# A change to a kernel

A Trainium2 kernel in raw Bass. Each change is traced through the code before it is run; then its result is given, and at the end why.

## The inputs

From the reference program:

~~~python
D_MODEL = 1024
BATCH = 1
SEQ = 256
DEPTH = 2
N_MIXERS = 3
D_FF = 2816
N_SUB = 3
EPS = 1e-6
A_HEADS = 8
A_DK = D_MODEL // A_HEADS
A_DV = D_MODEL // A_HEADS
A_CHUNK = 64
B_HEADS = 8
B_DH = D_MODEL // (2 * B_HEADS)
B_ROT = B_DH // 4
ROPE_THETA = 500000.0
Q_BLOCK = 128
C_WIDTH = 3
N_A = (DEPTH + 2) // N_MIXERS
N_B = (DEPTH + 1) // N_MIXERS
N_C = DEPTH // N_MIXERS
HEAD_DIM = 64
NSA_HEADS = 8
NSA_KV_GROUPS = 2
NSA_HPG = NSA_HEADS // NSA_KV_GROUPS
NSA_WIDTH = NSA_HEADS * HEAD_DIM
KV_WIDTH = NSA_KV_GROUPS * HEAD_DIM
CMP_BLOCK = 32
CMP_STRIDE = 16
CMP_HIDDEN = 128
SEL_BLOCK = 64
SEL_TOPK = 16
WINDOW = 512
GM_GROUPS = 8
GM_CHUNK = 128
GM_WIDTH = GM_GROUPS * HEAD_DIM
N_BRANCH = 2
ROPE_THETA_2 = 10000.0
NEG = -1e30
FORCE = 1e4
IN_SIZES = [NSA_WIDTH, 6 * KV_WIDTH, 3 * NSA_HEADS, 2 * GM_WIDTH, D_MODEL, D_MODEL]
IN_WIDTH = sum(IN_SIZES)
IN_SPLITS = np.cumsum(IN_SIZES)[:-1].tolist()
_drawn_inputs = setup_inputs
def setup_inputs(seed=0):
    out = dict(first_inputs(seed))
    for name, value in second_inputs(seed + 1).items():
        if name != "x":
            out[name + "_2"] = value
    return out
def setup_inputs(seed=0):
    import zlib
    import numpy as np
    out = dict(_drawn_inputs(seed))
    spreads = {}
    factors = {'a_onorm': 4.339,
     'b_qk_g': 5.111,
     'b_subln': 54.256,
     'cmp_pe_2': 52.242,
     'gm_ln_g_2': 61.268,
     'gm_ln_b_2': 69.567,
     'gm_bs_2': 46.308,
     'cmp_w1_2': 3.975,
     'cmp_w2_2': 3.597,
     'ffn_w_in_2': 3.253,
     'ffn_w_out_2': 3.278}
    for name, (base, spread) in spreads.items():
        noise = np.random.default_rng([zlib.crc32(name.encode()), seed]).standard_normal(out[name].shape)
        drawn = base * np.exp(spread * noise) if base else spread * noise
        out[name] = __import__('jax').numpy.asarray(drawn.astype(out[name].dtype))
    for name, factor in factors.items():
        out[name] = (out[name] * factor).astype(out[name].dtype)
    return out
~~~

## The kernel

This version passes the check below. Parts that the changes do not touch are left out, as marked.

~~~python
import math
from contextlib import ExitStack
import concourse.bass as bass
from concourse import mybir
F32 = mybir.dt.float32
F32R = mybir.dt.float32r
I32 = mybir.dt.int32
ACT = mybir.ActivationFunctionType
ALU = mybir.AluOpType
AX = mybir.AxisListType.X
P = 128
S = 256
NT = S // P
D = 1024
ND = D // P
F = 2816
CF = 256
NF = F // CF
PIECE = 2048
RING = 3
ADA_RING = 2
# ... lines 22 to 27 stand in the diff
LAMBDA_INIT = 0.8 - 0.6 * math.exp(-0.3)
# ... lines 29 to 32 left out
C_ID = 0
# ... lines 34 to 48 left out
def whole(order, width=512):
# ... lines 50 to 61 left out
    def next(self, sem, by=1):
        name = label(sem)
        self.n[name] = self.n.get(name, 0) + by
        per = self.per.get(name, 0) if self.i is not None else 0
        return self.i * per + self.n[name] if per else self.n[name]
    def enter(self, i, per):
        self.i, self.per, self.before = i, {label(s): k for s, k in per}, dict(self.n)
# ... lines 69 to 78 left out
def build(nc, T, out, upto=99):
    with ExitStack() as ctx:
        def sb(name, shape, dt=F32):
            return ctx.enter_context(nc.sbuf_tensor(name, shape, dt))
        def sem(name):
            return ctx.enter_context(nc.semaphore(name))
        PY = ctx.enter_context(nc.psum_tensor("PY", [P, 4, 512], F32))
        GU = ctx.enter_context(nc.psum_tensor("GU", [P, 2, 512], F32))
        TM = ctx.enter_context(nc.psum_tensor("TM", [P, 2, 512], F32))
        PYt = PY[:, :, :].rearrange("p b (d s) -> p (b d) s", d=2)
        raw = sb("raw", [P, RING, PIECE])
        wH = sb("wH", [P, RING, PIECE], F32R)
        wL = sb("wL", [P, RING, PIECE], F32R)
        ada = sb("ada", [P, ADA_RING, PIECE])
        x = sb("x", [P, NT, D])
        xn = sb("xn", [P, NT, D])
        xH = sb("xH", [P, ND, S], F32R)
        xL = sb("xL", [P, ND, S], F32R)
        lastH = sb("lastH", [P, PIECE], F32R)
        lastL = sb("lastL", [P, PIECE], F32R)
        hH = sb("hH", [P, 2, S], F32R)
        hL = sb("hL", [P, 2, S], F32R)
        sh = sb("sh", [P, 2, NT, CF])
# ... lines 102 to 107 stand in the diff
        vcb = sb("vcb", [P, 2, P])
# ... lines 109 to 112 left out
        mod = sb("mod", [P, 4 * MODS])
        cond = sb("cond", [P, D])
        vb = sb("vb", [P, P])
        hHt = sb("hHt", [P, 2, P], F32R)
        hLt = sb("hLt", [P, 2, P], F32R)
# ... lines 118 to 126 left out
        rstd = sb("rstd", [P, NT])
        scl = sb("scl", [P, ND])
        gcol = sb("gcol", [P, 2 * ND])
        gT = sb("gT", [2 * ND, P])
# ... lines 131 to 137 stand in the diff
        xL2 = xL[:, :, :].rearrange("p (b d) s -> p b (d s)", d=2)
        ident = cst[:, C_ID:C_ID + P]
        shf = sh[:, :, :, :].rearrange("p a t f -> p (a t f)")
        keys_ = [M[:, n * D:(n + 1) * D] for n in (0, 3)]
# ... lines 142 to 202 left out
        s_raw = [sem(f"s_raw{i}") for i in range(RING)]
        s_high = sem("s_high")
        s_split = sem("s_split")
        s_eaten = sem("s_eaten")
# ... lines 207 to 214 left out
        s_x = sem("s_x")
        s_xs = sem("s_xs")
        s_final = sem("s_final")
        s_up = sem("s_up")
        s_ss = sem("s_ss")
        s_var = sem("s_var")
        s_sd = sem("s_sd")
        s_y = sem("s_y")
        s_xn = sem("s_xn")
        s_xt = sem("s_xt")
        s_modf0 = sem("s_modf0")
        s_modf1 = sem("s_modf1")
# ... lines 227 to 281 left out
        PHASES = [(l, j) for l in range(4) for j in range(3)][:upto]
        PIECES = [20, 16, 26, 26]
        def ada_turns(l, j):
            if l == 0:
                return (ADA_FIRST, 10) if j == 0 else (16, 10)
# ... lines 287 to 292 stand in the diff
            t = Tally()
            def load(src, words=PIECE):
                slot = t.next("piece") % RING
                sp.wait_ge(s_split, t.next(s_split))
                for g in range(2):
                    half = slice(g * words // 2, (g + 1) * words // 2)
                    sp.dma_start(raw[:, slot, half], src[:, half]).then_inc(s_raw[slot], 16)
            def load_up(l, j, c, q):
                load(T["up_w"][l, j // 2, q][bass.ds(c, 1)].rearrange("c p n -> p (c n)"))
            def load_down(l, j, c):
                load(T["down_w"][l, j // 2][bass.ds(c, 1)].rearrange("c p n -> p (c n)"))
# ... lines 304 to 308 left out
            def gate_in(l, j):
                n = 3 * l + j
                sp.wait_ge(s_gd, 16 * (2 * l + 1 + j // 2))
# ... lines 312 to 319 stand in the diff
            def load_spatial(i):
                sp.dma_start(ws_, T["gm_ws"][i].rearrange("s (g t) -> s g t", t=P)).then_inc(s_gm, 16)
                for k, name in enumerate(("gm_ln_g_2", "gm_ln_b_2")):
                    sp.dma_start(ln_[:, k, :], T[name][i].unsqueeze(0).broadcast_to([P, 512])).then_inc(s_gm, 16)
            def load_mixer(w, pieces, l):
                at = 0
                for n, (k0, lo, width) in enumerate(pieces):
                    if l == 0 and n in (3, 6):
                        load_ada(MIXER_CHUNKS[n // 6], 0)
# ... lines 329 to 340 stand in the diff
                if n > START_RING:
                    sp.wait_ge(s_startfree, n - START_RING)
                sp.dma_start(start_[slot], T["ada_t"][2 * c + q]).then_inc(s_start[slot], 16)
            def load_cond(k):
                sp.dma_start(cond[:, :], T["cond"][k:k + 1, :].broadcast_to([P, D])).then_inc(s_cond, 16)
            def load_ada(c, q):
                v = T["ada_t"].rearrange("(c q) p n -> q p c n", q=2)
                slot = t.next("ada") % ADA_RING
                sp.wait_ge(s_adafree, t.next(s_adafree))
                sp.dma_start(ada[:, slot, :], v[q, :, bass.ds(c, 1), :].rearrange("p c n -> p (c n)")
                             ).then_inc(s_ada[slot], 16)
            def late_constants():
# ... lines 353 to 355 left out
                for to, name in ((vb[:, :], "a_onorm"), (vb2[:, 0:P], "b_qk_g"),
                                 (vb2[:, 2 * P:4 * P], "b_lam")):
                    n = to.shape[1]
                    sp.dma_start(to, T[name].rearrange(
# ... lines 360 to 367 stand in the diff
                c0, turns = ada_turns(l, j)
                def loop(first, count, with_ada, c=c0):
                    with sp.Fori(0, count) as i:
                        t.enter(i, [(s_split, 3), ("piece", 3), (s_adafree, 2 * with_ada), ("ada", 2 * with_ada)])
                        load_up(l, j, first + i, 0)
                        if with_ada and (l, j) == (2, 2):
                            sp.wait_ge(s_x, NT * (3 * l + 2))
                        if with_ada:
                            load_ada(c + i, 0)
                        load_up(l, j, first + i, 1)
                        if with_ada:
                            load_ada(c + i, 1)
                        load_down(l, j, first + i - 1)
                    t.leave(count)
# ... lines 382 to 392 stand in the diff
            load_cond(0)
            sp.dma_start(vec[:, :], T["vec_cols"]).then_inc(s_const, 16)
            sp.dma_start(ident, T["table"][:, C_ID:C_ID + P]).then_inc(s_const, 16)
# ... lines 396 to 419 left out
        def _(act):
            t = Tally(done=RING)
            def cut(words=PIECE, early=0):
                slot, to = t.next("piece") % RING, t.next("weights") % RING
                act.wait_ge(s_raw[slot], t.next(s_raw[slot], 32))
                act.wait_ge(s_eaten, t.next(s_eaten) - early)
                act.activation(wH[:, to, 0:words], raw[:, slot, 0:words], ACT.Copy).then_inc(s_high, 1)
            def cut_last():
                slot = t.next("piece") % RING
# ... lines 429 to 461 stand in the diff
                                       ACT.Copy).then_inc(s_xh, 1)
                    def modulate(b):
                        for d in (2 * b, 2 * b + 1):
                            ins = act.activation(modf[:, i, d, :], PT[:, i, d, :], ACT.Identity,
                                                 bias=mod[:, m + d:m + d + 1], scale=scl[:, d:d + 1])
                        ins.then_inc(s_modf1, 1)
                    act.wait_ge(s_modf0, t.next(s_modf0))
                    high(0)
                    act.wait_ge(s_xt, t.next(s_xt, 2))
# ... lines 471 to 482 stand in the diff
            def condition():
                act.wait_ge(s_cond, t.next(s_cond, 16))
                act.activation(cond[:, :], cond[:, :], ACT.Silu).then_inc(s_cs, 1)
            def hidden_high():
                act.wait_ge(s_ht, t.next(s_ht))
                act.activation(hH[:, :, :].rearrange("p f s -> p (f s)"), TM[:, 0, :], ACT.Copy).then_inc(s_hh, 1)
# ... lines 489 to 499 left out
            def ffn(l, j, before):
                norm(l, j, before)
                silu_tile(0)
                silu_tile(1)
                if (l, j) == (1, 2):
                    condition()
                def loop(count):
                    with act.Fori(0, count) as i:
                        t.enter(i, [("piece", 3), ("weights", 3), (s_eaten, 3), ("done", 3), (s_ht, 1)]
                                + [(s, 32) for s in s_raw])
                        cut()
                        hidden_high()
                        cut()
                        cut()
                        silu_gate()
# ... lines 515 to 520 stand in the diff
                act.wait_ge(s_gt, t.next(s_gt))
                act.activation(gT[0:rows, :], TM[0:rows, 1, 0:P], ACT.Copy).then_inc(s_grow, 1)
                cut()
# ... lines 524 to 535 stand in the diff
                root_table()
                high_tile(1)
                t.next("done", 2)
# ... lines 539 to 562 left out
            def hgrn():
# ... lines 564 to 589 left out
                evacuate(g_[:, :, 512:D], PY[:, 0:2, :], ACT.Silu)
                cut()
                root_table()
                head_norm(GUf, keys_[1])
# ... lines 594 to 599 stand in the diff
                act.activation(xH[:, 4 * grp:4 * grp + 4, :].rearrange("p (b d) s -> p b (d s)", d=2),
                               TM[:, :, :] if grp else PAb, ACT.Identity, scale=subln).then_inc(s_xh, 1)
            def exponentials(u, width):
# ... lines 603 to 610 left out
            def diff():
# ... lines 612 to 649 left out
                head_norm(GUf, xn[:, 0, :])
# ... lines 651 to 656 stand in the diff
                act.activation(dst, src, ACT.Copy).then_inc(s_aT, 1)
            def nsa(l):
                norm(l, 1, "ffn")
# ... lines 660 to 721 left out
                act.activation(xH[:, 0:4, :].rearrange("p d s -> p (d s)"), GUf, ACT.Copy).then_inc(s_xh, 1)
# ... lines 723 to 725 left out
                high_out(xH[:, 4:8, :].rearrange("p d s -> p (d s)"), TMf)
# ... lines 727 to 732 stand in the diff
                squares(i, True)
                root(i)
            before = None
# ... lines 736 to 742 stand in the diff
                elif l == 0:
                    hgrn()
                elif l == 1:
# ... lines 746 to 748 left out
                before = "mixer" if j == 1 else "ffn"
# ... lines 750 to 754 left out
        def _(dve):
# ... lines 756 to 759 left out
            def cut(words=PIECE):
                slot, to = t.next("piece") % RING, t.next("weights") % RING
                dve.wait_ge(s_high, t.next(s_high))
                dve.tensor_tensor(wL[:, to, 0:words], raw[:, slot, 0:words], wH[:, to, 0:words],
                                  ALU.subtract).then_inc(s_split, 1)
            def cut_last():
# ... lines 766 to 771 stand in the diff
                    ins = dve.tensor_tensor_reduce(w, w, cond[:, :], 1.0, 0.0, ALU.mult, ALU.add,
# ... lines 773 to 786 left out
            def root(i):
                dve.wait_ge(s_ss, t.next(s_ss))
                dve.tensor_scalar(st[:, 2 + i:3 + i], ssq[:, 2 * i:2 * i + 1], ssq[:, 2 * i + 1:2 * i + 2], EPS,
                                  ALU.add, ALU.add).then_inc(s_var, 1)
                dve.wait_ge(s_sd, t.next(s_sd))
                chained(dve.reciprocal(rstd[:, i:i + 1], st[:, 4 + i:5 + i]))
# ... lines 793 to 812 left out
            def output(i, h):
                half = slice(h * 512, (h + 1) * 512)
                chained(dve.tensor_tensor(xn[:, i, half], PY[:, 2 * i + h, :], gB[:, half], ALU.mult))
                dve.tensor_tensor(x[:, i, half], x[:, i, half], xn[:, i, half], ALU.add
                                  ).then_inc(s_x if h else s_xs, 1)
            def outputs_0(before):
                dve.wait_ge(s_gb, t.next(s_gb, 16))
                for h in range(2):
                    dve.wait_ge(s_y, t.next(s_y))
# ... lines 822 to 864 stand in the diff
                dve.tensor_tensor(sh[:, 1, :, :], sh[:, 0, :, :], GU[:, :, CF:2 * CF], ALU.mult).then_inc(s_h, 1)
            def hidden_low():
                dve.wait_ge(s_hh, t.next(s_hh))
                dve.tensor_tensor(hL[:, :, :].rearrange("p f s -> p (f s)"), TM[:, 0, :],
                                  hH[:, :, :].rearrange("p f s -> p (f s)"), ALU.subtract).then_inc(s_hl, 1)
# ... lines 870 to 872 left out
            def low_tile(i):
                dve.wait_ge(s_hh, t.next(s_hh))
                toks = slice(i * P, (i + 1) * P)
# ... lines 876 to 878 left out
            def ffn(l, j):
# ... lines 880 to 884 left out
                def loop(count, with_ada):
                    with dve.Fori(0, count) as i:
                        per = [("piece", 3), ("weights", 3), (s_high, 3), (s_silu, 1), (s_hh, 1)]
                        if with_ada:
                            per += [("ada", 2), (s_dve, 1), (s_adafree, 2)] + [(s, 16) for s in s_ada]
                        t.enter(i, per)
                        cut()
                        if with_ada:
                            ada_products(0)
                            ada_products(1)
                            t.next(s_adafree, 2)
                        hidden_low()
                        cut()
                        cut()
                        hidden()
                        if with_ada:
                            ada_store(c0 + i, s_adafree, t.next(s_adafree, 0))
                    t.leave(count)
                if (l, j) == (1, 0):
                    loop(3, 1)
                    lambda_and_positions()
                    c0 = c0 + 3
                    loop(3, 1)
                    angles_reduced()
                    c0 = c0 + 3
                    loop(NF - 9, 1)
                    c0 = c0 - 6
# ... lines 912 to 923 stand in the diff
                cut()
# ... lines 925 to 932 stand in the diff
                dve.wait_ge(s_sq, t.next(s_sq))
                chained(dve.tensor_reduce(st8[:, 2, 0:groups], sq, AX, ALU.add))
                dve.tensor_scalar(st8[:, 0, 0:groups], st8[:, 2, 0:groups], 1.0 / width, EPS,
                                  ALU.mult, ALU.add).then_inc(s_hvar, 1)
# ... lines 937 to 996 left out
            def hgrn():
# ... lines 998 to 1042 left out
                normed(1)
# ... lines 1044 to 1049 stand in the diff
                t.next(s_readA, 4)
# ... lines 1051 to 1057 left out
            def lambda_and_positions():
                for n in range(2):
                    at = 2 * P + n * P
# ... lines 1061 to 1117 left out
            def diff():
# ... lines 1119 to 1155 left out
                        low_group(0)
# ... lines 1157 to 1162 stand in the diff
            def keys_rotated(src, branch):
# ... lines 1164 to 1169 left out
            def gated(u, tile):
                width, stt = P * (tile + 1), stu[:, u % 2, :]
# ... lines 1172 to 1183 left out
            def nsa(l):
# ... lines 1185 to 1315 left out
                dve.wait_ge(s_eaten, t.next("done", 1))
                merged(0)
# ... lines 1318 to 1323 stand in the diff
                by_head = lambda a: a.rearrange("p (g n) -> p g n", n=P)
                factor = head_rstd(8, P, by_head(xn[:, 0, :]))
# ... lines 1326 to 1338 left out
            for c in range(ADA_FIRST):
                start_products(0)
                start_products(1)
# ... lines 1342 to 1353 stand in the diff
                    ffn(l, j)
                elif l == 0:
# ... lines 1356 to 1360 left out
                before = "mixer" if j == 1 else "ffn"
                pieces = 3 * NF if j != 1 else PIECES[l] - (22 if l > 1 else 0)
# ... lines 1363 to 1374 left out
        def _(pe):
            t = Tally(s_split=RING)
            def times_three(outs, aH, aL, wh, wl, first, last):
                n = len(outs)
                for i in range(n):
                    pe.matmul(outs[i], aH, wh[i], start=first, stop=False)
                for i in range(n):
                    pe.matmul(outs[i], aH, wl[i], start=False, stop=False)
                for i in range(n):
# ... lines 1384 to 1412 stand in the diff
            def turn_hidden():
# ... lines 1414 to 1426 left out
            def down(first):
                slot = t.next("piece") % RING
                pe.wait_ge(s_split, t.next(s_split))
# ... lines 1430 to 1450 stand in the diff
                        pe.wait_ge(s_h, t.next(s_h))
                        up(0)
                        turn_hidden()
                        up(1)
                        down(False)
                    t.leave(count)
# ... lines 1457 to 1468 left out
                turn_hidden()
# ... lines 1470 to 1481 stand in the diff
                pe.wait_ge(s_hl, t.next(s_hl))
                down_tile(0, downs, False)
                pe.wait_ge(s_h, t.next(s_h))
                turn_tile(0)
# ... lines 1486 to 1499 stand in the diff
                                      d == tiles[0], d == tiles[1])
                return ins
            def by_token(banks, q, width=512, tiles=(0, ND - 1)):
                slot = t.next("piece") % RING
                pe.wait_ge(s_split, t.next(s_split))
# ... lines 1505 to 1518 left out
            def by_channel(banks, q):
                slot = t.next("piece") % RING
                pe.wait_ge(s_split, t.next(s_split))
                channel_part(banks, q, slot, range(4)).then_inc(s_eaten, 1)
            def project(q, h, tiles=(0, ND - 1)):
                by_token([PY[:, 2 * i + h, :] for i in range(NT)], q, 512, tiles)
            def project_last(q, tiles=(0, ND - 1)):
# ... lines 1526 to 1534 stand in the diff
                if n > 1:
                    pe.wait_ge(s_z, t.next(s_z))
                at = 9 * grp + n
                if at > 1:
                    pe.wait_ge(s_sel, at - 1)
# ... lines 1540 to 1555 left out
            def turn_heads(grp, dst):
                pe.wait_ge(s_on, t.next(s_on))
                for h in range(4):
                    for i in range(NT):
                        ins = pe.transpose(dst[:, h * S + i * P:h * S + (i + 1) * P],
# ... lines 1561 to 1567 stand in the diff
                    pe.wait_ge(s_split, t.next(s_split))
# ... lines 1569 to 1645 left out
            def turn_weights(u, tile, maps):
                pe.wait_ge(s_a, t.next(s_a))
                for h in range(2):
                    for k in range(tile + 1):
                        n = h * (tile + 1) + k
# ... lines 1651 to 1657 stand in the diff
                following = lambda u: scores(u, u % 2, keys, heads(u), qT, PBb)
# ... lines 1659 to 1666 left out
                for u in range(8):
                    tile, first = u % 2, 4 * (u // 4)
# ... lines 1669 to 1725 left out
            def turn_tiles(dst, src):
                for d in range(4):
                    for i in range(NT):
# ... lines 1729 to 1735 stand in the diff
                        by_token([b[:, 0:width] for b in banks], q, width)
# ... lines 1737 to 1859 left out
                turn_tiles(TMf, lambda i, d: xn[:, i, d * P:(d + 1) * P])
                project(1, 1, (4, 3))
                pe.wait_ge(s_xl, t.next(s_xl))
# ... lines 1863 to 1877 stand in the diff
    p = np.arange(P)
# ... lines 1879 to 1891 left out
    for at, f in ((C_COS, np.cos), (C_SIN, np.sin)):
        v = f((token.astype(np.float32)[:, None] * inv[None, :]).astype(np.float64))
        a[:, at:at + NT * 32] = v.reshape(NT, P, 32).transpose(1, 0, 2).reshape(P, -1)
    for at, f in ((C_CCOS, np.cos), (C_CSIN, np.sin)):
# ... lines 1896 to 1908 left out
    both = lambda one, two: _np.concatenate([array(one), array(two)])
# ... lines 1910 to 1941 left out
~~~

## The check

Each version is built for the chip and then run in the instruction-level simulator with its race detector on. The run must end, and the outputs must be finite and agree with the reference within bounds. A version can fail by a data race, a semaphore race, a deadlock, NaN or inf, wrong values, a read of memory that it has not written, or a refusal by the build. The simulator fills memory that was never written with NaN and refuses most reads of bytes that still belong to an earlier tile.

## Change 1, to the kernel above

~~~diff
--- before.py
+++ after.py
@@ -22,6 +22,7 @@
 START_RING = 5
 ARENA = 13312
 MODS = 9 * ND
+FIRST_AT = 3 * D
 EPS = 1e-6
 NEG = -1e30
 NCMP = (S - 32) // 16 + 1
@@ -102,6 +103,10 @@
         gB = sb("gB", [P, D])
         cst = sb("cst", [P, C_END])
         M = sb("M", [P, ARENA])
+        arena_at = nc.sbuf_base - 4 * ARENA
+        firstH, firstL = ([nc.alloc_sbuf_tensor_at(f"first{part}{q}", [P, PIECE], F32R,
+                                                   offset=arena_at + 4 * (FIRST_AT + (2 * q + k) * PIECE))
+                           for q in range(2)] for k, part in enumerate("HL"))
         w2_ = sb("w2_", [P, 2, 64])
         hc_ = sb("hc_", [P, 32])
         hcv = sb("hcv", [P, 2, 64])
@@ -131,7 +136,6 @@
         acc = sb("acc", [P, 4])
         ssq = sb("ssq", [P, 2 * NT])
         modf = M[:, 0:2 * D].rearrange("p (t d s) -> p t d s", t=NT, d=ND)
-        diag = M[:, 2 * D:2 * D + NT * P].rearrange("p (t s) -> p t s", t=NT)
         start_ = [M[:, ARENA - (n + 1) * PIECE:ARENA - n * PIECE] for n in range(START_RING)]
         PT = PY[:, :, :].rearrange("p (t b) (d s) -> p t (b d) s", t=NT, s=P)
         xH2 = xH[:, :, :].rearrange("p (b d) s -> p b (d s)", d=2)
@@ -287,6 +291,11 @@
             if j == 0:
                 return 18 * l + 8, 10
             return 18 * l + 18, 8 if l < 3 else 0
+        def first_eaten(l):
+            return RING + 3 * NF * (2 * l + 1) + sum(PIECES[:l]) + 2
+        def after(l, j):
+            k = PHASES.index((l, j)) + 1
+            return PHASES[k] if k < len(PHASES) else None
         block = ctx.enter_context(nc.Block())
         @block.sync
         def _(sp):
@@ -312,8 +321,16 @@
                 if n:
                     sp.wait_ge(s_x, NT * n)
                 sp.dma_start(gB[:, :], T["gates"][n:n + 1].broadcast_to([P, D])).then_inc(s_gb, 16)
+            def load_first(stage, q):
+                l, j = stage
+                if j != 1:
+                    load_up(l, j, 0, q)
+                else:
+                    w = T["ab"[l] + "_w"] if l < 2 else T["c_w"][l - 2]
+                    load(w[:, q * PIECE:(q + 1) * PIECE])
             def load_compression(i):
                 sp.wait_ge(s_x, NT * (3 * i + 7))
+                sp.wait_ge(s_eaten, first_eaten(i + 2))
                 for k in range(2):
                     sp.dma_start(w1_[k], T["cmp_w1"][i, k]).then_inc(s_w1, 16)
                 sp.dma_start(w2_[:, :, :], T["cmp_w2_2"][i].rearrange("j f d -> f j d")).then_inc(s_w1, 16)
@@ -329,12 +346,16 @@
                         load_ada(MIXER_CHUNKS[n // 6], 1)
                     if n == 10:
                         gate_in(l, 1)
-                    if l > 1 and n == 4:
+                    if l > 1 and n == 5:
                         load_compression(l - 2)
                     if l > 1 and n == 7:
                         load_spatial(l - 2)
-                    load(w[:, at:at + 4 * width], 4 * width)
+                    if n > 1:
+                        load(w[:, at:at + 4 * width], 4 * width)
                     at += 4 * width
+                for q in range(2):
+                    if after(l, 1):
+                        load_first(after(l, 1), q)
             def load_start(c, q):
                 n = t.next("start")
                 slot = n % START_RING
@@ -360,8 +381,9 @@
                         "a n -> (a n)" if len(T[name].shape) == 2 else "a b n -> (a b n)").unsqueeze(0).broadcast_to(
                         [P, n])).then_inc(s_late, 16)
             def ffn(l, j):
-                load_up(l, j, 0, 0)
-                load_up(l, j, 0, 1)
+                if (l, j) == PHASES[0]:
+                    load_up(l, j, 0, 0)
+                    load_up(l, j, 0, 1)
                 if (l, j) == (1, 2):
                     sp.wait_ge(s_adafree, ADA_RING + 2 * 32)
                     load_cond(1)
@@ -382,11 +404,20 @@
                 if (l, j) == (0, 0):
                     loop(1, 5, 1)
                     late_constants()
-                    loop(6, turns - 5, 1, c0 + 5)
-                elif turns:
-                    loop(1, turns, 1)
-                if turns < NF - 1:
-                    loop(1 + turns, NF - 1 - turns, 0)
+                    loop(6, 3, 1, c0 + 5)
+                else:
+                    loop(1, NF - 3, turns > 0)
+                for q in range(2):
+                    c = NF - 2 + q
+                    load_up(l, j, c, 0)
+                    if turns >= c:
+                        load_ada(c0 + c - 1, 0)
+                    if after(l, j):
+                        load_first(after(l, j), q)
+                    load_up(l, j, c, 1)
+                    if turns >= c:
+                        load_ada(c0 + c - 1, 1)
+                    load_down(l, j, c - 1)
                 gate_out(l, j)
                 load_down(l, j, NF - 1)
                 gate_in(l, j)
@@ -429,33 +460,38 @@
                 act.wait_ge(s_raw[slot], t.next(s_raw[slot], 32))
                 t.next(s_eaten)
                 act.activation(lastH[:, :], raw[:, slot, :], ACT.Copy).then_inc(s_high, 1)
+            def cut_first(q):
+                slot = t.next("piece") % RING
+                act.wait_ge(s_raw[slot], t.next(s_raw[slot], 32))
+                act.activation(firstH[q][:, :], raw[:, slot, :], ACT.Copy).then_inc(s_high, 1)
             def root_table():
                 act.activation(st[:, 7:8], ones[:, :], ACT.Sqrt)
+            def square_half(i, h, first=False):
+                half = slice(h * 512, (h + 1) * 512)
+                if not first:
+                    s = s_x if h else s_xs
+                    act.wait_ge(s, t.next(s))
+                return act.activation(xn[:, i, half], x[:, i, half], ACT.Square, scale=1.0 / 32,
+                                      accum_out=ssq[:, 2 * i + h:2 * i + h + 1])
             def squares(i, first=False):
                 if first and i == 0:
                     act.wait_ge(s_in, 16)
-                for h in range(2):
-                    half = slice(h * 512, (h + 1) * 512)
-                    if not first:
-                        s = s_x if h else s_xs
-                        act.wait_ge(s, t.next(s))
-                    ins = act.activation(xn[:, i, half], x[:, i, half], ACT.Square, scale=1.0 / 32,
-                                         accum_out=ssq[:, 2 * i + h:2 * i + h + 1])
-                ins.then_inc(s_ss, 1)
+                square_half(i, 0, first)
+                square_half(i, 1, first).then_inc(s_ss, 1)
             def root(i):
                 act.wait_ge(s_var, t.next(s_var))
                 act.activation(st[:, 4 + i:5 + i], st[:, 2 + i:3 + i], ACT.Sqrt).then_inc(s_sd, 1)
             def norm(l, j, before):
                 m = (3 * l + j) * 3 * ND
+                if before:
+                    t.next(s_eaten, 2)
                 if before == "mixer":
                     root_table()
                 act.wait_ge(s_scl, t.next(s_scl))
+                if before:
+                    squares(0)
+                    root(0)
                 for i in range(NT):
-                    if before:
-                        squares(i)
-                        root(i)
-                    if before and i == 0:
-                        cut(early=before == "ffn")
                     toks = slice(i * P, (i + 1) * P)
                     def high(b):
                         act.activation(xH[:, 2 * b:2 * b + 2, toks], modf[:, i, 2 * b:2 * b + 2, :],
@@ -471,12 +507,15 @@
                     modulate(2)
                     act.wait_ge(s_modf0, t.next(s_modf0))
                     high(1)
+                    act.wait_ge(s_modf1, t.next(s_modf1))
+                    high(2)
                     modulate(3)
-                    act.wait_ge(s_modf1, t.next(s_modf1, 1))
-                    high(2)
-                    act.wait_ge(s_modf1, t.next(s_modf1, 1))
+                    act.wait_ge(s_modf1, t.next(s_modf1))
                     high(3)
-                cut(early=before == "ffn")
+                    if before and i == 0:
+                        squares(1)
+                        root(1)
+                cut(early={None: 0, "ffn": 3, "mixer": 2}[before])
             def silu_gate():
                 act.wait_ge(s_eaten, t.next("done", 2))
                 act.activation(sh[:, 0, :, :], GU[:, :, 0:CF], ACT.Silu).then_inc(s_silu, 1)
@@ -515,6 +554,8 @@
                         t.next("done")
                     t.leave(count)
                 loop(NF - 3)
+                if after(l, j):
+                    cut_first(0)
                 cut()
                 hidden_high()
                 rows = 2 * ND if j == 0 else ND
@@ -524,12 +565,12 @@
                 cut()
                 silu_gate()
                 t.next("done")
+                if after(l, j):
+                    cut_first(1)
                 cut()
                 cut()
                 cut_last()
                 hidden_high()
-                if (l, j) != PHASES[-1]:
-                    cut(early=1)
                 silu_tile(0)
                 high_tile(0)
                 silu_tile(1)
@@ -594,6 +635,8 @@
                 head_root(8)
                 cut()
                 high_out(xH[:, 4:8, :].rearrange("p d s -> p (d s)"), TMf)
+                cut_first(0)
+                cut_first(1)
                 t.next("done", 4)
             def high_group(grp):
                 act.wait_ge(s_ot, t.next(s_ot))
@@ -651,6 +694,8 @@
                 head_root(8)
                 cut()
                 high_group(1)
+                cut_first(0)
+                cut_first(1)
                 t.next("done", 4)
             def turned(dst, src):
                 act.wait_ge(s_ot, t.next(s_ot))
@@ -727,6 +772,8 @@
                 cut()
                 high_out(xH[:, 0:4, :].rearrange("p d s -> p (d s)"), TMf)
                 cut()
+                cut_first(0)
+                cut_first(1)
                 t.next("done", 8)
             condition()
             for i in range(NT):
@@ -736,7 +783,6 @@
             for l, j in PHASES:
                 if before is None:
                     cut()
-                if before != "ffn":
                     cut()
                 if j != 1:
                     ffn(l, j, before)
@@ -766,6 +812,10 @@
                 slot = t.next("piece") % RING
                 dve.wait_ge(s_high, t.next(s_high))
                 dve.tensor_tensor(lastL[:, :], raw[:, slot, :], lastH[:, :], ALU.subtract).then_inc(s_split, 1)
+            def cut_first(q):
+                slot = t.next("piece") % RING
+                dve.wait_ge(s_high, t.next(s_high))
+                dve.tensor_tensor(firstL[q][:, :], raw[:, slot, :], firstH[q][:, :], ALU.subtract).then_inc(s_split, 1)
             def products(q, piece, free):
                 for b in range(2):
                     w = piece[:, b * D:(b + 1) * D]
@@ -822,43 +872,55 @@
                     output(0, h)
                 if before == "ffn":
                     low_tile(1)
-            def outputs_1(before, pieces):
-                if before == "ffn":
+            def wait_output_1(before, pieces, h):
+                if h:
+                    dve.wait_ge(s_eaten, t.next("done"))
+                elif before == "ffn":
                     dve.wait_ge(s_y, t.next(s_y))
                     t.next("done", pieces - 1)
                 else:
                     dve.wait_ge(s_eaten, t.next("done", pieces - 1))
-                output(1, 0)
-                dve.wait_ge(s_eaten, t.next("done"))
-                output(1, 1)
-            def scaled_identity(i):
-                dve.tensor_scalar(diag[:, i, :], ident, rstd[:, i:i + 1], None, ALU.mult).then_inc(s_xn, 1)
+            def outputs_1(before, pieces):
+                for h in range(2):
+                    wait_output_1(before, pieces, h)
+                    output(1, h)
+            def scaled(i):
+                for h in range(2):
+                    half = slice(h * 512, (h + 1) * 512)
+                    dve.tensor_scalar(xn[:, i, half], x[:, i, half], rstd[:, i:i + 1], None, ALU.mult).then_inc(s_xn, 1)
             def boundary(l, j, before, pieces):
                 m = (3 * l + j) * 3 * ND
                 columns(l, j)
                 if before:
                     outputs_0(before)
                     root(0)
-                    scaled_identity(0)
-                    outputs_1(before, pieces)
+                    scaled(0)
                 for i in range(NT):
                     toks = slice(i * P, (i + 1) * P)
-                    if before and i == 1:
-                        root(1)
-                        scaled_identity(1)
-                    dve.wait_ge(s_xt, t.next(s_xt))
-                    for b in range(2):
-                        for d in (2 * b, 2 * b + 1):
-                            ins = dve.tensor_scalar(modf[:, i, d, :], PT[:, i, d, :], scl[:, d:d + 1],
-                                                    mod[:, m + d:m + d + 1], ALU.mult, ALU.add)
-                        ins.then_inc(s_modf0, 1)
-                    t.next(s_xt)
-                    for b in range(4):
+                    def low(b):
                         dve.wait_ge(s_xh, t.next(s_xh))
                         dve.tensor_tensor(xL[:, 2 * b:2 * b + 2, toks], modf[:, i, 2 * b:2 * b + 2, :],
                                           xH[:, 2 * b:2 * b + 2, toks], ALU.subtract).then_inc(s_xl, 1)
-                        if before and i == 0 and b == 1:
-                            cut()
+                    dve.wait_ge(s_xt, t.next(s_xt))
+                    for d in range(4):
+                        ins = dve.tensor_scalar(modf[:, i, d, :], PT[:, i, d, :], scl[:, d:d + 1],
+                                                mod[:, m + d:m + d + 1], ALU.mult, ALU.add)
+                        if d % 2:
+                            ins.then_inc(s_modf0, 1)
+                    t.next(s_xt)
+                    low(0)
+                    low(1)
+                    if before and i == 0:
+                        wait_output_1(before, pieces, 0)
+                        output(1, 0)
+                    low(2)
+                    if before and i == 0:
+                        wait_output_1(before, pieces, 1)
+                        output(1, 1)
+                    low(3)
+                    if before and i == 0:
+                        root(1)
+                        scaled(1)
                 cut()
             def hidden():
                 dve.wait_ge(s_silu, t.next(s_silu))
@@ -912,12 +974,16 @@
                 else:
                     loop(NF - 3, turns > 0)
                 gate_columns(l, j)
+                if after(l, j):
+                    cut_first(0)
                 if turns == NF - 1:
                     c0 = c0 + NF - 3
                     loop(1, 1)
                     c0 = c0 + 1
                 else:
                     loop(1, 0)
+                if after(l, j):
+                    cut_first(1)
                 cut()
                 if turns == NF - 1:
                     chunk(c0)
@@ -925,8 +991,6 @@
                 hidden_low()
                 cut_last()
                 hidden_tile(0)
-                if (l, j) != PHASES[-1]:
-                    cut()
                 low_tile(0)
                 hidden_tile(1)
             def head_rstd(groups, width, sq):
@@ -1044,6 +1108,8 @@
                 weighed(1)
                 cut()
                 low_out(xL[:, 4:8, :].rearrange("p d s -> p (d s)"), TMf, xH[:, 4:8, :].rearrange("p d s -> p (d s)"))
+                cut_first(0)
+                cut_first(1)
                 t.next(s_o)
                 t.next(s_ot, 2)
                 t.next(s_on, 2)
@@ -1157,6 +1223,8 @@
                 out_norm(1)
                 cut()
                 low_group(1)
+                cut_first(0)
+                cut_first(1)
                 t.next(s_at, 2)
                 t.next(s_ot, 2)
                 t.next(s_on, 6)
@@ -1318,6 +1386,8 @@
                 cut()
                 low_half(0, TMf)
                 cut()
+                cut_first(0)
+                cut_first(1)
                 t.next(s_merged)
                 t.next(s_readA, 5)
             def out_norm(grp):
@@ -1342,12 +1412,11 @@
                 ada_store(c, s_startfree, 2 * c + 2)
                 if c > 1:
                     root(c - 2)
-                    scaled_identity(c - 2)
+                    scaled(c - 2)
             before, pieces = None, 0
             for l, j in PHASES:
                 if before is None:
                     cut()
-                if before != "ffn":
                     cut()
                 boundary(l, j, before, pieces)
                 if j != 1:
@@ -1384,29 +1453,34 @@
                     ins = pe.matmul(outs[i], aL, wh[i], start=False, stop=last)
                 return ins
             def turn_x(i):
-                pe.wait_ge(s_xn, t.next(s_xn))
                 for d in range(ND):
-                    ins = pe.matmul(PT[:, i, d, :], x[:, i, d * P:(d + 1) * P], diag[:, i, :], start=True, stop=True)
+                    if d % 4 == 0:
+                        pe.wait_ge(s_xn, t.next(s_xn))
+                    ins = pe.transpose(PT[:, i, d, :], xn[:, i, d * P:(d + 1) * P], ident)
                     if d % 4 == 3:
                         ins.then_inc(s_xt, 1)
-            def norm_and_first(by_tile=False):
-                turn_x(0)
-                slots = [t.next("piece") % RING for _ in range(2)]
+            def norm_and_first(before, by_tile=False):
+                if before is None:
+                    turn_x(0)
+                    slots = [t.next("piece") % RING for _ in range(2)]
+                    high, low = ([w[:, slot, :] for slot in slots] for w in (wH, wL))
+                else:
+                    high, low = ([w[:, :] for w in part] for part in (firstH, firstL))
                 for i in range(NT):
                     toks = slice(i * P, (i + 1) * P)
                     for d in range(ND):
-                        if i == 0 and d % 4 == 0:
+                        if i == 0 and d % 4 == 0 and before != "ffn":
                             pe.wait_ge(s_split, t.next(s_split))
                         if d % 2 == 0:
                             pe.wait_ge(s_xl, t.next(s_xl))
-                        slot, b = slots[d // 4], slice(d % 4 * 512, (d % 4 + 1) * 512)
-                        ins = times_three([GU[:, i, :]], xH[:, d, toks], xL[:, d, toks], [wH[:, slot, b]],
-                                          [wL[:, slot, b]], d == 0, d == ND - 1)
+                        q, b = d // 4, slice(d % 4 * 512, (d % 4 + 1) * 512)
+                        ins = times_three([GU[:, i, :]], xH[:, d, toks], xL[:, d, toks], [high[q][:, b]],
+                                          [low[q][:, b]], d == 0, d == ND - 1)
                         if i == 1 and d % 4 == 3:
                             ins.then_inc(s_eaten, 1)
                         if by_tile and i == 0 and d == ND - 1:
                             ins.then_inc(s_up, 1)
-                        if i == 0 and d == 5:
+                        if i == 0 and d == (6 if before else 5):
                             turn_x(1)
             def up(q):
                 by_token([GU[:, i, :] for i in range(NT)], q)
@@ -1430,21 +1504,20 @@
                 pe.wait_ge(s_hl, t.next(s_hl))
                 down_tile(0, slot, first)
                 down_tile(1, slot, first).then_inc(s_eaten, 1)
-            def down_last(i):
+            def down_last(i, h):
                 a = slice(i * P, (i + 1) * P)
-                for h in range(2):
-                    for f in range(2):
-                        b = slice(f * D + h * 512, f * D + (h + 1) * 512)
-                        ins = times_three([PY[:, 2 * i + h, :]], hHt[:, f, :] if i else hH[:, f, a],
-                                          hLt[:, f, :] if i else hL[:, f, a], [lastH[:, b]],
-                                          [lastL[:, b]], False, f == 1)
-                    ins.then_inc(s_eaten if i and h else s_y, 1)
+                for f in range(2):
+                    b = slice(f * D + h * 512, f * D + (h + 1) * 512)
+                    ins = times_three([PY[:, 2 * i + h, :]], hHt[:, f, :] if i else hH[:, f, a],
+                                      hLt[:, f, :] if i else hL[:, f, a], [lastH[:, b]],
+                                      [lastL[:, b]], False, f == 1)
+                ins.then_inc(s_eaten if i and h else s_y, 1)
             def turn_tile(i):
                 for f in range(2):
                     ins = pe.transpose(TM[:, 0, f * S + i * P:f * S + (i + 1) * P], sh[:, 1, i, f * P:(f + 1) * P], ident)
                 ins.then_inc(s_ht, 1)
-            def ffn(l, j):
-                norm_and_first(True)
+            def ffn(l, j, before):
+                norm_and_first(before, True)
                 def loop(count):
                     with pe.Fori(0, count) as i:
                         t.enter(i, [("piece", 3), (s_split, 3), (s_h, 1), (s_hl, 1)])
@@ -1470,12 +1543,16 @@
                 rows = 2 * ND if j == 0 else ND
                 pe.wait_ge(s_gcol, t.next(s_gcol))
                 pe.transpose(TM[0:rows, 1, 0:P], gcol[:, 0:rows], ident).then_inc(s_gt, 1)
+                if after(l, j):
+                    t.next(s_split)
                 up(1)
                 down(False)
                 pe.wait_ge(s_h, t.next(s_h))
                 up(0)
                 turn_hidden()
                 ups, downs = t.next("piece") % RING, t.next("piece") % RING
+                if after(l, j):
+                    t.next(s_split)
                 pe.wait_ge(s_split, t.next(s_split))
                 token_tile(GU[:, 0, :], 1, ups, 0).then_inc(s_up, 1)
                 pe.wait_ge(s_split, t.next(s_split))
@@ -1486,14 +1563,18 @@
                 token_tile(GU[:, 1, :], 1, ups, 1).then_inc(s_eaten, 1)
                 pe.wait_ge(s_split, t.next(s_split))
                 pe.wait_ge(s_hl, t.next(s_hl))
-                down_last(0)
+                down_last(0, 0)
+                down_last(0, 1)
                 pe.wait_ge(s_h, t.next(s_h))
                 turn_tile(1)
                 down_tile(1, downs, False).then_inc(s_eaten, 1)
                 pe.wait_ge(s_hl, t.next(s_hl))
-                down_last(1)
-            def token_tile(bank, q, slot, i, width=512, tiles=(0, ND - 1)):
-                for k in range(4):
+                down_last(1, 0)
+                if after(l, j):
+                    turn_x(0)
+                down_last(1, 1)
+            def token_tile(bank, q, slot, i, width=512, tiles=(0, ND - 1), ks=range(4)):
+                for k in ks:
                     d = 4 * q + k
                     a, b = slice(i * P, (i + 1) * P), slice(k * width, (k + 1) * width)
                     ins = times_three([bank], xH[:, d, a], xL[:, d, a], [wH[:, slot, b]], [wL[:, slot, b]],
@@ -1526,9 +1607,15 @@
                 slots = [t.next("piece") % RING for _ in range(2)]
                 for i in range(NT):
                     for h in range(2):
+                        bank = PY[:, 2 * i + h, :]
                         if i == 0:
                             pe.wait_ge(s_split, t.next(s_split))
-                        token_tile(PY[:, 2 * i + h, :], q, slots[h], i, 512, tiles).then_inc(s_eaten if i else s_y, 1)
+                        if i and h:
+                            token_tile(bank, q, slots[h], i, 512, tiles, range(1))
+                            turn_x(0)
+                            token_tile(bank, q, slots[h], i, 512, tiles, range(1, 4)).then_inc(s_eaten, 1)
+                        else:
+                            token_tile(bank, q, slots[h], i, 512, tiles).then_inc(s_eaten if i else s_y, 1)
             def gram(grp, n):
                 if n == 0:
                     pe.wait_ge(s_first, t.next(s_first))
@@ -1561,7 +1648,7 @@
                                            swept_[grp][:, i * 512 + h * P:i * 512 + (h + 1) * P], ident)
                 ins.then_inc(s_ot, 1)
             def hgrn():
-                norm_and_first()
+                norm_and_first("ffn")
                 B = [PY[:, i, :] for i in range(NT)]
                 def open_piece():
                     slot = t.next("piece") % RING
@@ -1651,7 +1738,7 @@
                         ins = pe.transpose(TM[:, u % 2, n * P:(n + 1) * P], a_[u % 2][:, h, k * P:(k + 1) * P], ident)
                 ins.then_inc(s_at, 1)
             def diff():
-                norm_and_first()
+                norm_and_first("ffn")
                 A, B = [GU[:, i, :] for i in range(NT)], [PY[:, i, :] for i in range(NT)]
                 keys = lambda h: kT[:, h, :]
                 heads = lambda u: (u // 2 * 2, u // 2 * 2 + 1)
@@ -1729,7 +1816,7 @@
                         ins = pe.transpose(dst[:, d * S + i * P:d * S + (i + 1) * P], src(i, d), ident)
                 ins.then_inc(s_ot, 1)
             def nsa(l):
-                norm_and_first()
+                norm_and_first("ffn")
                 A, B = [GU[:, i, :] for i in range(NT)], [PY[:, i, :] for i in range(NT)]
                 def chunk(banks, width=512):
                     for q in range(2):
@@ -1863,15 +1950,17 @@
                 project_last(0, (4, 3))
             pe.sem_inc(s_eaten, RING)
             pe.wait_ge(s_const, N_CONST * 16)
+            before = None
             for l, j in PHASES:
                 if j != 1:
-                    ffn(l, j)
+                    ffn(l, j, before)
                 elif l == 0:
                     hgrn()
                 elif l == 1:
                     diff()
                 else:
                     nsa(l)
+                before = "mixer" if j == 1 else "ffn"
 def table():
     import numpy as np
     a = np.zeros((P, C_END), np.float32)
~~~

### Trace

1. Hunks in order.
- `FIRST_AT = 3*D`; `firstH`/`firstL`, four [P,2048] F32R tensors laid over `M`; `diag` removed.
- SP: `first_eaten`, `after`, `load_first`; `load_compression` gains an `s_eaten` wait and moves from n 4 to 5; mixer pieces 0 and 1 are fetched by the stage before; the ffn tail is peeled.
- ACT: `cut_first`, `square_half`, a reordered `norm`, `early` of 3 or 2.
- DVE: `cut_first`; `scaled` writes `xn` and gives two `s_xn`; tile 1 outputs go between the `low` calls.
- PE: `turn_x` transposes `xn`; `norm_and_first(before)` reads `firstH`/`firstL`; `turn_x(0)` moves inside `down_last` and `project_last`.

2. Overlay extent. The float offsets are 3072 + (2q+k)*2048, ending at 3072+8192 = 11264, below 13312. `modf` is 0..2047, so they are disjoint. `arena_at` is taken immediately after `M`, and 4*13312 = 53248 bytes back is its start if `sbuf_base` is the running top; the printed lines do not define it. The overlay adds no bytes.

3. Do the start slots collide? `start_` covers 13312-10240 = 3072 upward, all of the overlay. Its last reader is DVE in `start_products`, before `boundary` (0,0). ACT first writes `firstH` after `loop(NF - 3)`, and has by then waited for `s_modf0`, which DVE raises after those products. Ordered.

4. Piece order in an ffn tail, NF = 11. SP loop: c = 1..8. Then up(9,0), first0, up(9,1), down8, up(10,0), first1, up(10,1), down9, down10. ACT: `norm` cuts up(1,0); each trip cuts (c,1), down, (c+1,0), ending at up(9,0); then first0, up(9,1), down8, up(10,0), first1, up(10,1), down9, `cut_last`. DVE: the loop to up(9,0), first0, one trip of three, first1, up(10,1), down9, last. PE skips one `s_split` before `up(1)` and one before the last `ups`. All four agree. `ada`: turns 10 gives chunks c0+8 and c0+9 in the tail; turns 8 ends at c = 8; (0,0) does 5+3+2. The counts hold.

5. Mixer order: `if n > 1` skips two pieces, already loaded as firsts, and two firsts follow at the end. ACT and DVE end each mixer with `cut_first(0)`, `cut_first(1)`. PE has consumed all earlier splits by `project_last`, and with before "mixer" it waits `s_split` at d = 0 and d = 4. With "ffn" the skipped values are below values it waited for later, so the data is ordered.

6. Is a weight slot overwritten early? Let up(10,0) have ordinal k: up(10,1) k+1, down9 k+2, last k+3, firsts k+4 and k+5, up(1,0) k+6. The ring previously held up(10,0), whose eating brings `s_eaten` to k+3. `t.next(s_eaten)` is k+6, less 3: exactly k+3. After a mixer there is no last: k+5-2 = k+3. The next two cuts wait for the firsts eaten, stricter than needed, but PE eats those without needing these cuts. No cycle.

7. `first_eaten(l)`: RING 3, plus 33 pieces for 2l+1 ffns, plus earlier mixers, plus 2. For l = 2: 3+165+36+2 = 206, precisely after both firsts. Can it hang? SP has issued pieces 2, 3, 4; PE needs only firsts, `s_xl` and `s_xn`, ACT's norm cut only piece 2. It is met. `load_spatial` at n = 7 comes later on SP, behind this wait.

8. Does a mixer write the overlay while PE reads it? `GU` is complete only with the second first piece eaten, so its evacuation follows the read. Other early arena writers are in omitted lines. At the end, `high_out` and `high_group` wait `s_ot`, behind PE's transposes and DVE's producers; ACT's and DVE's `cut_first` come after. The ffn write to `firstH` follows cuts that waited for much later `s_eaten` values.

9. `turn_x(0)` in `down_last`: PT tile 0 is banks 0 and 1. PE waits `s_xn`, from `scaled(0)`, after `output(0,0)` and `output(0,1)` read those banks. Those need `s_y` from `down_last(0,*)`, already issued; `root(0)` needs ACT `squares(0)`, after `high_tile(1)`, whose `s_ht` PE has already produced. No cycle. Bank 3 holds a partial sum meanwhile; the PSUM page of the Trainium skill says a first flag clears only the written bank and quadrants, so banks 0 and 1 leave it alone.

10. Bank traffic then: DVE reads bank 0 after one `s_xt`, ACT reads bank 1 after two, and DVE reads bank 2 only after the third `s_y` (ffn) or the penultimate `s_eaten` (mixer). PE is on bank 3. `output(1,1)` waits for the final `s_eaten`. No two engines share a bank.

11. `project_last`: PE still reads `xH` tokens 128..255 for `ks` 1..3 while ACT writes tokens 0..127. Tile 0 reads of `xH` and `xL` precede `turn_x(0)` on PE. Disjoint.

12. `turn_x(1)` moves to d = 6. PE needs the fourth `s_xl` first, given by `low(3)`; DVE then does `root(1)`, `scaled(1)`. ACT `squares(1)` follows `high(3)` and waits for `s_xs`, `s_x` from outputs DVE issued before `low(3)`. PE's wait blocks none of them. `s_xn` is two per tile on both sides.

13. `xn` hazards. ACT squares write `xn`; DVE `scaled` follows `s_ss`. DVE reads `x` written by itself, but through ACT's wait for `s_x`, so visible. `rstd` is `chained`. Later writers of `xn` come after PE's first pieces are eaten, beyond both `turn_x`. At the start, `squares(i, True)` raises `s_ss` before `scaled`.

14. `s_modf1`: `modulate(2)` gives n+1, awaited before `high(2)`; `modulate(3)` gives n+2, awaited before `high(3)`. DVE takes `s_xh` in the order 0,1,2,3. The last stage has `after` None: no firsts, no `turn_x(0)`, and unchanged `outputs_1` counts.

15. Weighing: the riskiest new access is the overlay write at stage ends against arena readers, closed by `s_ot` before `cut_first`, and the read against compression DMAs, closed by `first_eaten`. What stays open is unprinted arena use and the allocation call. No fault follows from the printed lines, so the forecast is a pass.

Verdict before the run: it passes the check (chance of passing: 80 in 100).

### Result

The version passed the check. It also gave the right result on a Trainium2 chip.

## Why change 1 passed

A near version failed with a data race:

~~~text
PsumBankConflict: PSUM bank conflict (core 0): DVE READ(PY) and the earlier Activation READ(PY) both use PSUM bank 0, partitions 0-31, and nothing orders them: the earlier instruction is Activation instruction #10 and engine DVE is only synchronized with Activation instructions through #9.
Prior Instruction I-1342 : ACT Activation wait:S[s_xt]>=1 out=[dt.float32@M_set+256:[[13312, 128], [1, 128]]] in=[dt.float32@PY_set+256:[[2048, 128], [1, 128]], dt.float32@mod_set+2:[[288, 128], [1, 1]], dt.float32@scl_set+2:[[8, 128], [1, 1]], 0] func=ActivationFunctionType.Identity 
[cut]
~~~

From that version to this one:

~~~diff
--- before.py
+++ after.py
@@ -502,15 +502,15 @@
                                                  bias=mod[:, m + d:m + d + 1], scale=scl[:, d:d + 1])
                         ins.then_inc(s_modf1, 1)
-                    act.wait_ge(s_xt, t.next(s_xt))
-                    modulate(1)
                     act.wait_ge(s_modf0, t.next(s_modf0))
                     high(0)
+                    act.wait_ge(s_xt, t.next(s_xt, 2))
+                    modulate(2)
+                    act.wait_ge(s_modf0, t.next(s_modf0))
+                    high(1)
                     act.wait_ge(s_modf1, t.next(s_modf1))
-                    high(1)
-                    act.wait_ge(s_xt, t.next(s_xt))
-                    for b in (2, 3):
-                        modulate(b)
-                        act.wait_ge(s_modf1, t.next(s_modf1))
-                        high(b)
+                    high(2)
+                    modulate(3)
+                    act.wait_ge(s_modf1, t.next(s_modf1))
+                    high(3)
                     if before and i == 0:
                         squares(1)
@@ -903,8 +903,9 @@
                                           xH[:, 2 * b:2 * b + 2, toks], ALU.subtract).then_inc(s_xl, 1)
                     dve.wait_ge(s_xt, t.next(s_xt))
-                    for d in range(2):
+                    for d in range(4):
                         ins = dve.tensor_scalar(modf[:, i, d, :], PT[:, i, d, :], scl[:, d:d + 1],
                                                 mod[:, m + d:m + d + 1], ALU.mult, ALU.add)
-                    ins.then_inc(s_modf0, 1)
+                        if d % 2:
+                            ins.then_inc(s_modf0, 1)
                     t.next(s_xt)
                     low(0)
~~~

`PT` puts d 0 to 3 of a tile in one PSUM bank and d 4 to 7 in the next. At a boundary, DVE and ACT both read `PT`, and no wait orders all of DVE's reads against ACT's (ACT's first `s_modf0` wait covers only d 0 and 1), so they must stay on different banks. DVE keeps to the first bank with `for d in range(4):`. ACT waits `act.wait_ge(s_xt, t.next(s_xt, 2))` and starts at `modulate(2)`, d 4 and 5, in the second.

The near version gave DVE only `for d in range(2):` and let ACT run `modulate(1)` after one `s_xt`. The message shows this. ACT reads `PY_set+256` with `scl_set+2` and `mod_set+2`, which is d = 2 of tile 0 in the first stage, and `PY_set+256` lies in bank 0. The DVE read is likely the `tensor_scalar` on d 0 or 1; its id is not printed. Both follow PE's first `s_xt`, and neither waits for the other.

The rule comes from the message and from the Trainium skill's PSUM page: two engines on one bank and quadrant collide, two reads included. Different columns of the bank do not help. The kernel before the change had the same split by bank, DVE on b 0 and 1 and ACT from `modulate(2)`.

The trace in hindsight. The forecast was right. Step 10 decided it: "DVE reads bank 0 after one s_xt, ACT reads bank 1 after two", which is the split that the near version lost. One detail of steps 1 and 9 is loose: in the ffn `turn_x(0)` is not inside `down_last` but between the calls `down_last(1, 0)` and `down_last(1, 1)`; the argument does not depend on it. The counts hold on recount: 3072 + 8192 = 11264 below 13312 (step 2), 5 + 3 + 2 = 10 turns (step 4), (k+6) - 3 = k+3 and (k+5) - 2 = k+3 (step 6), 3 + 165 + 36 + 2 = 206 (step 7). Step 2 rested on a guess about `sbuf_base`. Step 8 rested on left-out lines: `high_out` is not defined in print, nor are the early arena writers of the mixers. The clean run settles both doubts for the checker.

To carry over. When the share of a PSUM tile read by ACT and by DVE is moved, map each engine's column range to its 2 KiB bank. Unordered reads of disjoint columns in one bank and quadrant still conflict.
